# A change to a kernel

A Trainium2 kernel in raw Bass. Each change is traced through the code before it is run; then its result is given, and at the end why.

## The inputs

From the reference program:

~~~python
D_MODEL = 1024
BATCH = 1
SEQ = 512
DEPTH = 2
CTX_LEN = 256
GRID_W = 64
MIX_W = D_MODEL
FOURIER_W = MIX_W // 4
FOURIER_GROUPS = 4
FOURIER_GD = FOURIER_W // FOURIER_GROUPS
POOL_W = MIX_W // 4
POOL_WINDOWS = (2, 4, 8, 16)
POOL_GD = POOL_W // len(POOL_WINDOWS)
ATTN_W = MIX_W - FOURIER_W - POOL_W
QK_DIM = 64
V_DIM = 2 * QK_DIM
N_HEADS = ATTN_W // V_DIM
QK_W = N_HEADS * 2 * QK_DIM
Q_BLOCK = 128
ROPE_THETA = 10000.0
EPS = 1e-6
A_OFF = 0
B_OFF = A_OFF + FOURIER_W
Q_OFF = B_OFF + POOL_W
K_OFF = Q_OFF + QK_W
V_OFF = K_OFF + QK_W
G_OFF = V_OFF + ATTN_W
IN_W = G_OFF + MIX_W
HEAD_DIM = 128
RET_HEADS = D_MODEL // (2 * HEAD_DIM)
RET_DK = HEAD_DIM
RET_DV = HEAD_DIM
HGRN_HEADS = D_MODEL // (2 * HEAD_DIM)
HGRN_DK = HEAD_DIM
HGRN_DV = HEAD_DIM
RET_WIDTH = RET_HEADS * RET_DV
HGRN_WIDTH = HGRN_HEADS * HGRN_DV
MIX_WIDTH = RET_WIDTH + HGRN_WIDTH
RET_QK_W = RET_HEADS * RET_DK
HGRN_QK_W = HGRN_HEADS * HGRN_DK
IN_COLS = sum(SPLIT_SIZES)
D_FF = 2816
def setup_inputs(seed=0):
    out = dict(first_inputs(seed))
    for name, value in second_inputs(seed + 1).items():
        if name != "x":
            out[name + "_2"] = value
    return out
def setup_inputs(seed=0):
    import zlib
    import numpy as np
    out = dict(_drawn_inputs(seed))
    spreads = {}
    factors = {'norm_g': 3.99,
     'qk_norm_g': 8.0,
     'lam_vecs': 4.487,
     'subln_g': 7.383,
     'ret_norm_w_2': 26.189,
     'hgrn_norm_w_2': 27.146,
     'hgrn_lb_logits_2': 8.0,
     'norm1_w_2': 6.784,
     'norm2_w_2': 7.677,
     'ada_b_2': 3.791,
     'conv_b_2': 47.022,
     'final_norm_w_2': 7.33}
    for name, (base, spread) in spreads.items():
        noise = np.random.default_rng([zlib.crc32(name.encode()), seed]).standard_normal(out[name].shape)
        drawn = base * np.exp(spread * noise) if base else spread * noise
        out[name] = jnp.asarray(drawn.astype(out[name].dtype))
    for name, factor in factors.items():
        out[name] = (out[name] * factor).astype(out[name].dtype)
    return out
~~~

## The kernel

This version passes the check below. Parts that the changes do not touch are left out, as marked.

~~~python
import math
from collections import namedtuple
import numpy as np
import concourse.bass as bass
from concourse import mybir
F32 = mybir.dt.float32
F32R = mybir.dt.float32r
BF16 = mybir.dt.bfloat16
I32 = mybir.dt.int32
ALU = mybir.AluOpType
ACT = mybir.ActivationFunctionType
AX = mybir.AxisListType.X
P = 128
D = 1024
KT = D // P
TX = 512
TC = 256
TA = TX + TC
# ... lines 19 to 21 left out
HEADS = 4
FF = 2816
FFH = FF // P // 2
LEVELS = (1, 2, 4, 8, 16, 32, 64)
# ... lines 26 to 29 left out
X_, C_ = slice(0, TX), slice(TX, TA)
HALVES = (slice(0, QK), slice(QK, P))
LENGTHS = (((0, TX), (TX, TC)), ((0, TX),))
# ... lines 33 to 36 left out
SH1, SC1, G1, SH2, SC2, G2 = range(0, 48, 8)
# ... lines 38 to 41 left out
    at, places = 0, {}
# ... lines 43 to 68 left out
def tables():
# ... lines 70 to 73 left out
    half = np.kron(np.eye(2), np.ones((QK, QK)))
# ... lines 75 to 85 left out
    square = ["ident", "ones", "ones_half", "rot_axial", "dft_c", "dft_ns"]
# ... lines 87 to 122 left out
    for half in LEVELS:
# ... lines 124 to 128 left out
SIGNALS = """
# ... lines 130 to 134 left out
    mod_landed0 mod_landed1 mod_done
# ... lines 136 to 142 stand in the diff
    gate_curved
# ... lines 144 to 159 left out
SPAN = (TA, TX)
def unit(l, h, q):
    return l * HEADS * QUERIES[0] + h * QUERIES[l] + q
class Kernel:
    def __init__(self, nc, dram):
        self.nc, self.dram = nc, dram
        self.sem = Signals(*(nc.alloc_semaphore(name) for name in SIGNALS))
# ... lines 167 to 177 left out
    def place(self, name, shape, dt=F32, at=None):
        size = 4
        for n in shape[1:]:
            size *= n
        t = self.nc.alloc_sbuf_tensor_at(name, shape, dt, offset=self.top if at is None else at)
        if at is None:
            self.top += (size + 31) // 32 * 32
        return t
    def place_shared(self):
        self.top = 16640
        self.xT = self.place("xT", [P, KT, TA])
# ... lines 189 to 192 left out
        self.mod1 = self.place("mod1", [P, 2, 2, 24])
        self.mod2 = self.place("mod2", [P, 96])
        self.act_c = self.place("act_c", [P, 16])
        self.eps = self.place("eps", [P, 1])
        self.small = self.place("small", [P, 64])
        self.roots = self.place("inverse_roots", [P, 48])
        self.ssq = self.place("summed_squares", [P, TA])
        self.lower = self.top
        self.ps = self.nc.alloc_psum_tensor("ps", [P, 8, 512], F32)
    def place_first(self):
        low = self.lower
        self.h_hi = self.place("h_hi", [P, KT, TA], F32R)
        self.h_lo = self.place("h_lo", [P, KT, TA], F32R)
        self.lamv = self.place("lamv", [P, 2, 4, QK], at=low + 8192)
        self.lam_products = self.place("lam_products", [P, 2, 2, QK], at=low + 12288)
        self.first_mod_rows = [self.place(f"first_mod_rows{b}", [P, MOD_COLS], at=low + 14336 + 2048 * b)
                               for b in (0, 1)]
# ... lines 210 to 214 left out
        self.wblk = self.place("group_weights", [P, 2, 2, 2, P])
# ... lines 216 to 232 left out
        self.norm_h = [self.place(f"norm_h{b}", [P, TA], at=scratch + (3 + b) * 3072) for b in range(3)]
        self.square = self.place("square", [P, TA], at=scratch + 6 * 3072)
# ... lines 235 to 238 left out
        self.conditions = self.place("conditions", [P, 2, D])
        self.f_cw = self.place("f_cw", [P, 2, 2, P])
# ... lines 241 to 249 left out
    def place_second(self):
        self.top = self.lower
        self.h2 = [self.place(f"h_second_{n}", [P, KT, TX], F32R) for n in ("hi", "lo")]
        self.ring.append(tuple([self.place(f"w_{kind}_second{j}", [P, SLOT], dt) for j in (0, 1)]
                               for kind, dt in (("raw", F32), ("hi", F32R), ("lo", F32R))))
# ... lines 255 to 261 stand in the diff
        self.g_q = self.place("g_query", [P, HEADS * TX])
# ... lines 263 to 280 left out
        self.square2 = self.place("square_second", [P, TX], at=gates + 12288)
        self.final_y = self.place("final", [P, KT, TX], at=base)
# ... lines 283 to 288 stand in the diff
    def modulation(self, l, first, n=1):
        return self.mod2[:, 48 * l + first:48 * l + first + n]
    def banks(self, b, n):
        return self.ps[:, :, :].rearrange("p b n -> p (b n)")[:, b * 512:b * 512 + n]
    def column(self, name, k=0, n=1):
        return self.cols[:, self.col[name] + k:self.col[name] + k + n]
    def weight_tile(self, name, l, n, first=0, k=KT):
        return self.dram[name][l].rearrange("(k p) n -> p k n", p=P)[:, first:first + k, n * P:(n + 1) * P]
    def plan_tiles(self):
        self.tiles, self.stage_tiles, s = [], {}, self.sem
# ... lines 299 to 306 left out
        for l in (0, 1):
            bank = 1
            for n in (*range(TILE_Q), *heads, *range(TILE_G, TILE_G + KT)):
# ... lines 310 to 316 stand in the diff
                add(("out", l), n, KT, 0, self.weight_tile("w_out", l, n), mixed, parts, "v")
        for l in (0, 1):
            heads = [tile + r for r in range(HEADS) for tile in (RQ, RK, RV)]
            for i, n in enumerate((*range(HF, HI), *range(HQ, HF), *range(HI, HG), *heads, *range(RG, HQ), *range(HG, 32))):
                add(("in2", l), n, KT, 1, self.weight_tile("w_in_2", l, n), h2, only_x(i % 2), "a")
            for n in range(8):
                add(("out2", l), n, KT, 1, self.weight_tile("w_out_2", l, n), mixed2, only_x(n % 2), "v")
# ... lines 324 to 326 left out
                        add(("ffn", l, half), i, KT, 1, self.weight_tile(name, l, half * FFH + i), h2, only_x(j), "v")
                for n in range(8):
                    add(("down", l, half), n, FFH, 1, self.weight_tile("w_down_2", l, n, half * FFH, FFH), act,
                        only_x(n % 2), "v")
# ... lines 331 to 348 left out
        second = self.stage_tiles["in2", 0][0]
# ... lines 350 to 359 left out
    def plan_chunks(self):
        self.chunks, self.chunks_done = {}, {}
        done, turns, landed, last = 0, {}, [0, 0], {}
# ... lines 363 to 376 left out
        def second(stage, i):
            nonlocal n
            place = ("in", "out", "in2", "ffn").index(stage[0])
            beside(stage, i, place, self.dram["ada_w_turned"][n // 48, n % 48 * P:(n % 48 + 1) * P, :],
                   3 if place < 2 else 2 + place + 2 * stage[1],
                   [((1, 1, 0, 0)[place], self.mod2[:, n:n + 1], self.column("ada_b_2", n))])
            n += 1
        early = [(0, 16 + c) for c in range(8)] + [(1, c) for c in range(16)]
        for i, (l, c) in enumerate(early):
            first(*((("in", 0), i + 1) if i < 20 else (("out", 0), i - 19)), l, c, (0, 1))
        for i in range(1, 21):
            if i <= 8:
# ... lines 389 to 402 stand in the diff
    instruction.then_inc(k.sem.vector_step, 1)
    k.vector_steps += 1
    k.nc.vector.wait_ge(k.sem.vector_step, k.vector_steps)
# ... lines 406 to 410 left out
def round_tile(k, u):
    raw, hi, _ = k.buffers[u]
    k.nc.scalar.wait_ge(*k.landed[u])
    if u >= 2:
        k.nc.scalar.wait_ge(k.sem.weight_used, u - 1)
    k.nc.scalar.activation(hi, raw, ACT.Copy).then_inc(k.sem.weight_rounded, 1)
def split_tile(k, u):
    raw, hi, lo = k.buffers[u]
    k.nc.gpsimd.wait_ge(k.sem.weight_rounded, u + 1)
    k.nc.gpsimd.tensor_tensor(lo, raw, hi.bitcast(F32), ALU.subtract).then_inc(k.sem.weight_split, 1)
def multiply_rows(k, u, p, rows, ready=None, after=None):
    t, tensor = k.tiles[u], k.nc.tensor
    _, hi, lo = k.buffers[u]
    bank, first, count = t.parts[p]
    if rows[0] == 0:
        tensor.wait_ge(k.sem.weight_split, u + 1)
        if k.bank_free[u][p]:
            tensor.wait_ge(*k.bank_free[u][p])
    for q in rows:
        if ready:
            ready(q)
        cut = slice(q * P, (q + 1) * P)
        for n, (w, x) in enumerate(((hi, t.pair[0]), (hi, t.pair[1]), (lo, t.pair[0]))):
            last = tensor.matmul(k.ps[:, bank, 0:count], w[:, cut], x[q][:, first:first + count],
                                 start=(q == 0 and n == 0), stop=(q == t.k - 1 and n == 2))
        if q == t.k - 1:
            last.then_inc(k.part_done[u][p][0], 1)
        if after:
            after(q)
# ... lines 440 to 463 stand in the diff
        if evacuate:
            evacuate(u)
# ... lines 466 to 473 stand in the diff
def load_chunks(k, stage, i):
    for c in k.chunks.get((stage, i), ()):
# ... lines 476 to 481 left out
def sum_chunk(k, c):
    vector, (conditions, w, products) = k.nc.vector, k.mod_places[c.place]
    vector.wait_ge(k.sem.condition_ready, c.conditions)
    vector.wait_ge(*c.landed)
    for n, (v, out, bias) in enumerate(c.outs):
        if c.done + n:
            vector.wait_ge(k.sem.mod_done, c.done + n)
        vector.tensor_tensor_reduce(out=products[:, :], in0=w[c.buffer][:, :], in1=conditions[:, v, :], scale=1.0,
                                    scalar=bias, op0=ALU.mult, op1=ALU.add, accum_out=out).then_inc(k.sem.mod_done, 1)
# ... lines 491 to 493 left out
def scalar_load_condition(k, place, v, which, done=0):
    if done:
        k.nc.scalar.wait_ge(k.sem.mod_done, done)
    k.nc.scalar.dma_start(k.mod_places[place][0][:, v, :], k.dram["conditions"][which:which + 1, :].broadcast_to(
        [P, D])).then_inc(k.sem.condition_landed, 16)
def silu_conditions(k, place, earlier, rows):
    k.nc.scalar.wait_ge(k.sem.condition_landed, 16 * (earlier + len(rows)))
# ... lines 501 to 524 stand in the diff
        n = 3 * call + q // 3 + 1
        if q % 3:
            k.nc.tensor.wait_ge(k.sem.h_low_g, 5 * call + q - q // 3)
        else:
            k.nc.tensor.wait_ge(k.sem.h_low_v, n)
    return ready
def norm_invert(k, call, t):
    vector, roots = k.nc.vector, k.roots[:, 0:t // P]
    vector.wait_ge(k.sem.norm_rooted, call + 1)
# ... lines 534 to 547 stand in the diff
            vector.wait_ge(s.modulated, 8 * call + q - 2)
        vector.tensor_tensor(tmp[q % 3][:, 0:t], k.xT[:, q, 0:t], rstd, ALU.mult).then_inc(s.normed, 1)
    def modulate(q):
        if gains and q % 4 == 0:
            gains(q // 4)
        vector.wait_ge(s.normed, 8 * call + q + 1)
        if q >= 3:
            if (q - 3) % 3:
                vector.wait_ge(s.h_low_g, 5 * call + (q - 3) - (q - 3) // 3)
            else:
                vector.wait_ge(s.h_low_v, 3 * call + (q - 3) // 3 + 1)
        for first, count, gain, shift in segments:
# ... lines 560 to 578 left out
def norm_scalar(k, call, t, segments, tmp, pair, gains=None):
# ... lines 580 to 585 left out
        for first, count, gain, shift in segments:
# ... lines 587 to 592 left out
def norm_gpsimd(k, call, t, h, pair, middle=None):
    s, gpsimd = k.sem, k.nc.gpsimd
    for q in range(KT):
        if middle and q == 3:
            middle()
        if q % 3:
            gpsimd.wait_ge(s.modulated, 8 * call + q + 1)
            gpsimd.wait_ge(s.h_high, 8 * call + q + 1)
            gpsimd.tensor_tensor(pair[1][:, q, 0:t], h[q % 3][:, 0:t], pair[0][:, q, 0:t].bitcast(F32),
                                 ALU.subtract).then_inc(s.h_low_g, 1)
# ... lines 603 to 628 left out
def place_of(k, i, cut=slice(0, TA)):
    return k.proj[:, i, cut]
def key_place(k, h, cut=slice(0, TA)):
    return k.proj[:, 4 + 3 * h, cut]
def query_place(k, h, cut=slice(0, TA)):
    return k.proj[:, 5 + 3 * h, cut]
# ... lines 635 to 648 stand in the diff
        pool_tensor(k, l, s - 23)
    attention_tensor(k, l, s)
    h, r = head_at(s, 21, 12)
    if h is not None:
        rope_tensor(k, l, h, r)
    norm_heads_tensor(k, l, s)
    for h, j in scored_at(l, s):
        score_tensor(k, l, h, j)
def fourier_tensor(k, l, s):
    n, tensor = k.sem, k.nc.tensor
    if s == 3:
# ... lines 660 to 666 stand in the diff
        g = (6, 9).index(s)
        tensor.wait_ge(*k.evacuated[k.stage_tiles["in", l][g]])
        for q in range(SPAN[l] // P):
            last = tensor.transpose(k.banks(5 - 2 * g, TA)[:, q * P:(q + 1) * P], place_of(k, g, slice(q * P, (q + 1) * P)),
# ... lines 671 to 707 left out
    n, tensor, (first, length, g) = k.sem, k.nc.tensor, pool_parts(l)[m]
# ... lines 709 to 713 left out
    n, tensor, at, own = k.sem, k.nc.tensor, HEADS * l + h, k.stage_tiles["in", l]
# ... lines 715 to 755 left out
def score_tensor(k, l, h, j):
    n, tensor, at = k.sem, k.nc.tensor, unit(l, h, j)
    first, count = keys_of(j)
    cut = slice(j * P, (j + 1) * P)
# ... lines 760 to 769 left out
    def view(piece):
        _, bank, column, b, w = piece
# ... lines 772 to 777 left out
        own = HALVES[piece[0]]
# ... lines 779 to 794 left out
        at, (first, count) = unit(l, h, j), keys_of(j)
# ... lines 796 to 804 left out
        at, (first, count) = unit(l, h, j), keys_of(j)
# ... lines 806 to 820 left out
        at = s - spread
# ... lines 822 to 833 left out
        at = 6 * (h % 2) + c
        last = tensor.matmul(k.ps[:, 7, at:at + 1], k.head_sq[h % 2][:, c * P:(c + 1) * P], k.ones[:, 0:1], start=True,
                             stop=True)
    last.then_inc(n.head_summed, 1)
def spread_first_head(k, l, h, p, bank):
    n, tensor, (first, count) = k.sem, k.nc.tensor, LENGTHS[l][p]
# ... lines 840 to 843 left out
        at = 6 * (h % 2) + first // P + c
        last = tensor.matmul(k.ps[:, bank, c * P:(c + 1) * P], k.head_roots[:, at:at + 1].broadcast_to([P, P]), k.ident,
                             start=True, stop=True)
    last.then_inc(n.head_spread, 1)
def first_scalar(k, l):
    own = k.stage_tiles["in", l]
    for s in range(STEPS):
        i = s // 4
        if s % 4 == 2 and len(k.tiles[own[i]].parts) == 2:
            first_evacuate(k, l, i, 0)
# ... lines 854 to 860 stand in the diff
            silu_conditions(k, 0, 2, (1,))
# ... lines 862 to 875 left out
def first_evacuate(k, l, i, p):
    n, scalar, u = k.sem, k.nc.scalar, k.stage_tiles["in", l][i]
    t = k.tiles[u]
    bank, first, count = t.parts[p]
    product, cut = k.ps[:, bank, 0:count], slice(first, first + count)
# ... lines 881 to 890 left out
    else:
        h, kind = divmod(i - 4, 3)
        at = HEADS * l + h
        if kind == 2:
            scalar.activation(place_of(k, i, cut), product, ACT.Copy).then_inc(n.evacuated_a, 1)
        else:
# ... lines 897 to 902 left out
            scalar.activation(place_of(k, i, cut), product, ACT.Copy,
                              scale=k.column("qk_norm_g", 2 * l + 1 - kind)).then_inc(n.evacuated_a, 1)
def fourier_scalar(k, l, s):
# ... lines 906 to 912 stand in the diff
        scalar.wait_ge(n.f_turned, 2 * l + g + 1)
        scalar.activation(k.f_tok[:, 0:SPAN[l] // P, g, :], k.banks(5 - 2 * g, SPAN[l]).rearrange("p (q n) -> p q n", n=P),
                          ACT.Copy).then_inc(n.f_copied, 1)
    if 11 <= s < 15:
        g, c = divmod(s - 11, 2)
        scalar.wait_ge(n.f_mixed, f_moves(l) + s - 10)
        scalar.activation(k.f_bx[:, g, c, :], k.ps[:, (2, 5, 6, 3)[s - 11], :], ACT.Copy).then_inc(n.f_moved, 1)
    if s in (16, 17):
        g = s - 16
        scalar.wait_ge(n.f_product, 4 * l + g + 1)
        scalar.activation(place_of(k, g, X_), k.ps[:, (4, 2)[g], :], ACT.Copy).then_inc(n.f_stored, 1)
# ... lines 924 to 936 left out
    n, scalar, (first, length, g) = k.sem, k.nc.scalar, pool_parts(l)[m]
# ... lines 938 to 941 left out
    n, scalar, at = k.sem, k.nc.scalar, HEADS * l + h
    if r in (0, 5):
        j = (0, 5).index(r)
        count = 2 * (TA, SPAN[l])[j] // P
# ... lines 946 to 959 left out
    n, scalar, at = k.sem, k.nc.scalar, HEADS * l + h
# ... lines 961 to 977 left out
        at = unit(l, h, j)
# ... lines 979 to 982 left out
        at, (first, count) = unit(l, h, j), keys_of(j)
# ... lines 984 to 989 left out
        at, (first, count) = unit(l, h, j), keys_of(j)
# ... lines 991 to 999 left out
    for g, (heads, squared, _, rooted, _) in enumerate(HEAD_GROUPS):
# ... lines 1001 to 1015 left out
def root_first_heads(k, l, g):
    n, scalar = k.sem, k.nc.scalar
    scalar.wait_ge(n.head_varied, first_groups(l) + g + 1)
    roots = roots_of_group(k, g)
# ... lines 1020 to 1027 left out
    own = k.stage_tiles["in", l]
# ... lines 1029 to 1053 left out
def gate_vector(k, l, i, p):
    n, vector, u = k.sem, k.nc.vector, k.stage_tiles["in", l][i]
    bank, first, count = k.tiles[u].parts[p]
    vector.wait_ge(n.gate_curved, KT * parts_of(0) * l + parts_of(l) * (i - 16) + p + 1)
    place = place_of(k, GATE_AT[i - 16], slice(first, first + count))
    vector.scalar_tensor_tensor(place, place, 1.0, k.ps[:, bank, 0:count], ALU.add, ALU.mult).then_inc(n.evacuated_v, 1)
def pool_vector(k, l, m):
# ... lines 1061 to 1063 left out
    first, length, g = pool_parts(l)[m]
    cut, edge = slice(first, first + length), 16
    low, high, whole = slice(0, 64), slice(64, P), slice(0, P)
# ... lines 1067 to 1074 left out
    sums = [(1, 0, -1, 0, 7, whole), (2, 1, -1, 1, 6, high if g == 0 else whole)]
# ... lines 1076 to 1088 left out
        last = vector.tensor_tensor(mean[rows, g, cut], mean[rows, g, cut], pad[rows, 0, edge:edge + length], ALU.subtract)
# ... lines 1090 to 1093 left out
    n, vector, at = k.sem, k.nc.vector, HEADS * l + h
# ... lines 1095 to 1098 left out
        count = 2 * SPAN[l] // P
# ... lines 1100 to 1107 left out
        place, sines = (key_place, query_place)[j](k, h, X_), k.ssq[:, X_]
# ... lines 1109 to 1116 left out
        first, count = LENGTHS[0][j]
        place = key_place(k, h, slice(first, first + count))
# ... lines 1119 to 1122 left out
    n, vector, at, t = k.sem, k.nc.vector, HEADS * l + h, SPAN[l]
# ... lines 1124 to 1140 left out
    n, vector, at = k.sem, k.nc.vector, unit(l, h, j)
# ... lines 1142 to 1148 left out
    n, vector, at = k.sem, k.nc.vector, unit(l, h, j)
    count = keys_of(j)[1]
# ... lines 1151 to 1163 left out
        at = s - spread
# ... lines 1165 to 1170 left out
        totals, at = k.first_sums[:, h, 0:blocks], 6 * (h % 2)
        settle_vector(k, vector.scalar_tensor_tensor(k.head_eps[:, at:at + blocks], totals, EPS, totals, ALU.mult, ALU.mult))
        last = vector.scalar_tensor_tensor(k.head_roots[:, at:at + blocks], k.ps[:, 7, at:at + blocks], 1.0 / P,
                                           k.head_eps[:, at:at + blocks], ALU.mult, ALU.add)
    last.then_inc(n.head_varied, 1)
def invert_first_heads(k, l, g):
    n, vector, roots = k.sem, k.nc.vector, roots_of_group(k, g)
    vector.wait_ge(n.head_rooted, first_groups(l) + g + 1)
    vector.reciprocal(roots, roots).then_inc(n.head_inverted, 1)
def scale_first_head(k, l, h, p, bank):
    n, vector, (first, count) = k.sem, k.nc.vector, LENGTHS[l][p]
    vector.wait_ge(n.head_spread, spread_place(l, h, p) + 1)
    value = query_place(k, h, slice(first, first + count))
    vector.scalar_tensor_tensor(value, value, k.small[:, 8 + l:9 + l], k.ps[:, bank, 0:count], ALU.mult, ALU.mult).then_inc(
        n.head_scaled, 1)
def gate_row(k, l, row):
    n, vector, t, u = k.sem, k.nc.vector, SPAN[l], k.stage_tiles["in", l][16 + row]
# ... lines 1188 to 1195 left out
def first_gpsimd(k, l):
# ... lines 1197 to 1203 stand in the diff
            prepare_gpsimd(k, l, h, own[s // 4] + 2, KT * l + max(0, (s - 66) // 4))
# ... lines 1205 to 1207 left out
    n, gpsimd, at = k.sem, k.nc.gpsimd, HEADS * l + h
# ... lines 1209 to 1213 left out
        own = HALVES[m]
# ... lines 1215 to 1223 left out
def first_out_tensor(k, l):
    n, own = k.sem, k.stage_tiles["out", l]
    parts = range(parts_of(l))
    def ready(q):
        k.nc.tensor.wait_ge(n.row_low, KT * l + q + 1)
# ... lines 1229 to 1242 left out
    own = k.stage_tiles["out", l]
# ... lines 1244 to 1250 left out
def first_out_vector(k, l):
    vary_first_heads(k, l, 2, (3,))
    invert_first_heads(k, l, 2)
    for p in range(parts_of(l)):
# ... lines 1255 to 1261 stand in the diff
    rest_of_row(k, l, KT - 1)
    k.nc.gpsimd.wait_ge(*k.evacuated[own[0] - 1])
    for i, u in enumerate(own):
# ... lines 1265 to 1267 left out
def start_sync(k):
# ... lines 1269 to 1273 left out
    for half in (0, 1):
        rows = slice(half * KT // 2, (half + 1) * KT // 2)
        sync.dma_start(k.xT[:, rows, :], dram["tokens"][:, rows, :]).then_inc((s.x_landed0, s.x_landed1)[half], 16)
# ... lines 1277 to 1292 left out
def first_mod_tensor(k, half):
# ... lines 1294 to 1304 left out
    for j in (2 * half, 2 * half + 1):
# ... lines 1306 to 1312 stand in the diff
    s, scalar = k.sem, k.nc.scalar
    for j in (2 * half, 2 * half + 1):
# ... lines 1315 to 1317 left out
        scalar.activation(k.first_mod_rows[j % 2][0:2, :], k.ps[0:2, 6 + j % 2, :], ACT.Copy).then_inc(
            s.first_mod_copied, 1)
def first_mod_vector(k, half):
    s, vector = k.sem, k.nc.vector
    vector.wait_ge(s.first_mod_turned, 2 * half + 2)
    for v in (0, 1):
# ... lines 1324 to 1330 stand in the diff
    vector.wait_ge(s.norm_gain_ready, 2 * half + 2)
def start_scalar(k):
    s, scalar = k.sem, k.nc.scalar
    scalar.wait_ge(s.columns_landed, 16)
    scalar.activation(k.act_c[:, :], k.column("c", 0, 16), ACT.Silu).then_inc(s.conditions_ready, 1)
    scalar.wait_ge(s.lam_dots, 1)
    scalar.activation(k.small[:, 2:6], k.small[:, 2:6], ACT.Exp).then_inc(s.lam_exp, 1)
    first_mod_scalar(k, 0)
    scalar.wait_ge(s.eps_set, 1)
def start_vector(k):
# ... lines 1341 to 1343 left out
    vector.memset(k.eps[:, :], EPS).then_inc(s.eps_set, 1)
# ... lines 1345 to 1351 left out
    for l in range(2):
# ... lines 1353 to 1359 stand in the diff
                                           dots[:, 2 * l:2 * l + 1], ALU.add, ALU.subtract)
    last.then_inc(s.lam_ready, 1)
def first_norm_segments(k, l):
    return [(0, TX, k.norm_gain[:, l, 0, :], k.mod1[:, l, 0, 0:8]),
            (TX, TC, k.norm_gain[:, l, 1, :], k.mod1[:, l, 1, 0:8])]
def first_norm_gain(k, l, first, n):
    s, vector = k.sem, k.nc.vector
    for v in range(2):
        vector.scalar_tensor_tensor(k.norm_gain[:, l, v, first:first + n], k.mod1[:, l, v, 8 + first:8 + first + n], 1.0,
                                    k.column("norm_g", 8 * l + first, n), ALU.add, ALU.mult).then_inc(s.norm_gain_ready, 1)
def first_sync(k, l):
    s, sync, own = k.sem, k.nc.sync, k.stage_tiles["in", l]
# ... lines 1372 to 1379 left out
def first_residual(k, l):
    def evacuate(u):
        t, vector, whole = k.tiles[u], k.nc.vector, slice(0, SPAN[l])
        for v, (bank, first, count) in enumerate(t.parts):
            x = k.xT[:, t.n, first:first + count]
            vector.wait_ge(*k.part_done[u][v])
# ... lines 1386 to 1392 stand in the diff
    lg, e = k.column("hgrn_lb_logits_2", 0, 8), k.small[:, 16:24]
    mx, tot = k.small[:, 24:28], k.small[:, 28:32]
    settle_vector(k, vector.tensor_tensor(mx, lg[:, 0:4], lg[:, 4:8], ALU.max))
    for l in range(2):
        last = vector.tensor_tensor(e[:, 4 * l:4 * l + 4], lg[:, 4 * l:4 * l + 4], mx, ALU.subtract)
    last.then_inc(s.bound_max, 1)
    vector.wait_ge(s.bound_exp, 1)
    settle_vector(k, vector.tensor_tensor(tot, e[:, 0:4], e[:, 4:8], ALU.add))
    settle_vector(k, vector.reciprocal(tot, tot))
    for l in range(2):
        last = vector.tensor_tensor(e[:, 4 * l:4 * l + 4], e[:, 4 * l:4 * l + 4], tot, ALU.mult)
    settle_vector(k, last)
    settle_vector(k, vector.tensor_tensor(mx, e[:, 0:4], e[:, 4:8], ALU.add))
    vector.tensor_tensor(k.bounds[:, 0, :], e[:, 0:4], e[:, 0:4], ALU.subtract)
    vector.tensor_tensor(k.bounds[:, 1, :], mx, e[:, 0:4], ALU.subtract).then_inc(s.bounds_ready, 1)
def bounds_scalar(k):
    scalar = k.nc.scalar
    scalar.wait_ge(k.sem.bound_max, 1)
    scalar.activation(k.small[:, 16:24], k.small[:, 16:24], ACT.Exp).then_inc(k.sem.bound_exp, 1)
def layer_vectors(k, l, j):
    s, vector = k.sem, k.nc.vector
    vector.wait_ge(s.mod_done, k.chunks_done[((("out", 1), ("in2", 0)), (("ffn", 0, 1), ("in2", 1)))[l][j]])
    vector.scalar_tensor_tensor(k.gains2[:, 8 * j:8 * j + 8], k.modulation(l, (SC1, SC2)[j], 8), 1.0,
                                k.column(("norm1_w_2", "norm2_w_2")[j], 8 * l, 8), ALU.add, ALU.mult).then_inc(
        s.layer_vectors_ready, 1)
    if j == 0:
        vector.wait_ge(s.bounds_ready, 1)
        settle_vector(k, vector.tensor_scalar(k.keep, k.bounds[:, l, :], -1.0, 1.0, ALU.mult, ALU.add))
    vector.wait_ge(s.layer_vectors_ready, 2 * l + j + 1)
# ... lines 1422 to 1430 left out
def second_residual(k, l, gate, squares):
    def evacuate(u):
        t, vector = k.tiles[u], k.nc.vector
        x = k.xT[:, t.n, X_]
        vector.wait_ge(k.sem.weight_used, u + 1)
        vector.scalar_tensor_tensor(x, k.ps[:, t.parts[0][0], :], k.modulation(l, gate + t.n), x, ALU.mult,
# ... lines 1437 to 1443 stand in the diff
def level_bank(j):
    return 2 + 2 * (j % 2)
def right_half(x, half):
# ... lines 1447 to 1455 stand in the diff
        tensor.wait_ge(s.g_key, at + HEADS)
# ... lines 1457 to 1501 left out
def mixer_tensor_end(k, l, i):
    s, tensor, at = k.sem, k.nc.tensor, HEADS * l
    if 9 <= i < 16:
        j = i - 9
        half, bank = LEVELS[j], level_bank(j)
# ... lines 1507 to 1570 left out
        last = tensor.matmul(k.ps[:, 2, 4 * n + q:4 * n + q + 1], square_place(k, n)[:, q * P:(q + 1) * P], k.ones[:, 0:1],
                             start=True, stop=True)
# ... lines 1573 to 1579 left out
        last = tensor.matmul(k.ps[:, 3 + n % 3, q * P:(q + 1) * P], k.roots[:, 4 * n + q:4 * n + q + 1].broadcast_to([P, P]),
                             k.ident, start=True, stop=True)
# ... lines 1582 to 1589 left out
    return (n + HEADS) % (2 * HEADS)
# ... lines 1591 to 1597 stand in the diff
            scalar_load_condition(k, 2, 0, 2)
# ... lines 1599 to 1602 left out
def mixer_evacuate(k, l, i):
    s, scalar, u = k.sem, k.nc.scalar, k.stage_tiles["in2", l][i]
    t, at = k.tiles[u], HEADS * l
# ... lines 1606 to 1684 left out
def mixer_ready(k, l):
    def ready(q):
        k.nc.tensor.wait_ge(k.sem.m_high, 8 * l + q + 1)
        k.nc.tensor.wait_ge(k.sem.head_low, 8 * l + q + 1)
    return ready
def mixer_vector(k, l):
# ... lines 1691 to 1693 left out
    for i in range(len(own)):
# ... lines 1695 to 1712 left out
        if i in (23, 27):
            group = (23, 27).index(i)
            vector.wait_ge(s.m_rooted, 2 * l + group + 1)
            roots = k.roots[:, 16 * group:16 * group + 16]
# ... lines 1717 to 1811 left out
def ffn_scalar(k, l, half):
    s, scalar = k.sem, k.nc.scalar
    def evacuate(u):
        i = k.tiles[u].n
        if u % 2 == 0:
            scalar.wait_ge(s.weight_used, u + 1)
            if i:
                scalar.wait_ge(*k.evacuated[u - 1])
            scalar.activation(k.conv[:, :], k.ps[:, 0, :], ACT.Identity, bias=k.column("conv_b_2", 22 * l + half * FFH + i),
                              scale=k.column("conv_w_2", 66 * l + 44 + half * FFH + i)).then_inc(s.conv_linear, 1)
        else:
# ... lines 1823 to 1828 stand in the diff
        i = k.tiles[u].n
        n = (2 * l + half) * FFH + i + 1
# ... lines 1831 to 1837 left out
        else:
# ... lines 1839 to 1843 left out
            vector.tensor_tensor(k.act_lo[:, i, :], k.actf[:, :], k.act_hi[:, i, :].bitcast(F32),
                                 ALU.subtract).then_inc(s.ffn_low, 1)
    return evacuate
def final_vector(k):
# ... lines 1848 to 1854 stand in the diff
    for q in range(0, KT, 2):
        sync.wait_ge(s.final_scaled, q + 2)
        sync.dma_start(k.dram["out"][:, q:q + 2, :], k.final_y[:, q:q + 2, :]).then_inc(s.out_stored, 16)
    sync.wait_ge(s.out_stored, 16 * KT // 2)
def first_tile(k, stage):
    return k.stage_tiles[stage][0]
def tensor_program(k):
# ... lines 1862 to 1868 left out
    for l in range(2):
        norm_tensor(k, 2 + 2 * l, TX)
        mixer_tensor(k, l, norm_ready(k, 2 + 2 * l))
# ... lines 1872 to 1880 stand in the diff
    start_vector(k)
    for l in range(2):
        t = SPAN[l]
        if l:
            vector.wait_ge(k.sem.mod_done, k.chunks_done["in", 0])
            first_norm_gain(k, 1, 0, KT)
# ... lines 1887 to 1908 stand in the diff
    start_scalar(k)
    def gains(half):
# ... lines 1911 to 1953 stand in the diff
# ... lines 1954 to 1981 left out
~~~

## The check

Each version is built for the chip and then run in the instruction-level simulator with its race detector on. The run must end, and the outputs must be finite and agree with the reference within bounds. A version can fail by a data race, a semaphore race, a deadlock, NaN or inf, wrong values, a read of memory that it has not written, or a refusal by the build. The simulator fills memory that was never written with NaN and refuses most reads of bytes that still belong to an earlier tile. The race detector takes semaphore waits and drains, with what follows from them, as order. Queue order serves between TensorE's matmuls and transposes, except in the row-tile case below; on another engine it does not order a compute instruction's write after an earlier compute instruction's read, whatever the distance. It also counts as data races, when nothing orders them, two engines on one PSUM bank and 32-partition quadrant, reads included; two matmuls from different row tiles of one tiling mode into one bank and quadrant; and two Pool instructions in which different Q7 cores both read or both write the same 16 partitions, the cores being counted from each operand's start partition. A wait on an engine's compute instruction covers its earlier compute instructions. Most reads of SBUF or PSUM bytes last written under another tensor's name are refused, padding included.

## Change 1, to the kernel above

~~~diff
--- before.py
+++ after.py
@@ -136,7 +136,7 @@
     vector_step scalar_step
     eps_set conditions_ready lam_dots lam_exp lam_ready
     first_mod_product first_mod_copied first_mod_turned norm_gain_ready
-    squares_summed norm_summed norm_rooted norm_inverted norm_spread normed modulated h_high h_low_v h_low_g
+    squares_summed last_squared norm_summed norm_rooted norm_inverted norm_spread normed modulated h_high h_low_v h_low_g
     f_fold f_folded f_turned f_copied f_mixed f_moved f_product f_stored
     pool_mean pool_product pool_stored
     qk_summed qk_rooted qk_inverted k_widened k_spread k_scaled qk_turned qk_roped v_turned v_copied
@@ -255,7 +255,6 @@
         self.rope2 = self.place("rope_half", [P, 2, TX])
         self.decay = self.place("decay", [P, HEADS, TX])
         self.masks = self.place("level_masks", [P, P + QK * len(LEVELS)], I32)
-        self.bounds = self.place("lower_bounds", [P, 2, HEADS])
         base = self.top
         self.f, self.key, self.g_diag = (self.place(f"g_{n}", [P, HEADS * TX]) for n in ("decay", "key", "scores"))
         self.g_v = self.place("g_value", [P, HEADS, 4, P])
@@ -283,6 +282,7 @@
         for tag, at in (("mixer", gates), ("ffn", gates + 16384)):
             self.mod_places.append(self.place_mods(tag, at + 4096, 2, self.place(f"conditions_{tag}", [P, 1, D], at=at)))
         self.gains2, self.keep = self.small[:, 32:48], self.small[:, 48:52]
+        self.bounds = self.small[:, 52:60].rearrange("p (l h) -> p l h", l=2)
     def place_mods(self, tag, at, buffers, conditions):
         return (conditions, [self.place(f"mod_w_{tag}{j}", [P, D], at=at + 4096 * j) for j in range(buffers)],
                 self.place(f"mod_products_{tag}", [P, D], BF16, at=at + 4096 * buffers))
@@ -310,7 +310,7 @@
                 parts = []
                 for first, count in LENGTHS[0 if TILE_K <= n < TILE_G else l]:
                     bank = 1 - bank
-                    parts.append((bank, first, count))
+                    parts.append(((7, 2)[bank] if l == 0 and n == 1 else bank, first, count))
                 add(("in", l), n, KT, 0, self.weight_tile("w_in", l, n), h, parts, "v" if n >= TILE_G else "a")
             for n in range(8):
                 parts = [(4 * (n % 2) + p, *cut) for p, cut in enumerate(LENGTHS[l])]
@@ -389,14 +389,14 @@
                 first(("in", 1), i, 1, 15 + i, (0,))
             else:
                 second(("in", 1), i)
-        for i in range(1, 8):
+        for i in range(1, 7):
             second(("out", 1), i)
         for l in (0, 1):
-            for i in range(24):
-                second(("in2", l), max(i, 3))
+            for i in sorted([*range(3, 24), *((13,) if l == 0 else (9, 13, 17))]):
+                second(("in2", l), i)
             for half in (0, 1):
-                for i in sorted([*range(4, 22, 2), *((5, 9, 13) if l == 0 and half else ())]):
-                    if n < (96 if l else 64):
+                for i in sorted([*range(4, 22, 2), *(() if l else (5, 9, 13))]):
+                    if n < 96:
                         second(("ffn", l, half), i)
         assert n == 96, n
 def settle_vector(k, instruction):
@@ -440,24 +440,33 @@
 def multiply_tile(k, u, ready=None, after=None):
     for p in range(len(k.tiles[u].parts)):
         multiply_rows(k, u, p, range(k.tiles[u].k), ready, after)
+def multiply_pair(k, u, ready):
+    for q in range(k.tiles[u].k):
+        for v in (u, u + 1):
+            for p in range(len(k.tiles[v].parts)):
+                multiply_rows(k, v, p, (q,), ready)
 def linear_sync(k, stage):
     for u in k.stage_tiles[stage]:
         load_tile(k, u)
-def linear_gpsimd(k, stage, then):
+def linear_gpsimd(k, stage, then, first=0):
     own = k.stage_tiles[stage]
     for i, u in enumerate(own):
-        if u != own[-1] or then:
+        if i >= first and (u != own[-1] or then):
             split_tile(k, u + 1)
         if i == 1:
             k.nc.gpsimd.wait_ge(*k.evacuated[own[0]])
         load_chunks(k, stage, i + 1)
-def linear_tensor(k, stage, ready=None):
-    for i, u in enumerate(k.stage_tiles[stage]):
-        multiply_tile(k, u, ready if i == 0 else None)
-def linear_scalar(k, stage, then, evacuate=None, conditions=None):
+def linear_tensor(k, stage, ready=None, pair=False):
+    own = k.stage_tiles[stage]
+    if pair:
+        multiply_pair(k, own[0], ready)
+    for i, u in enumerate(own):
+        if i >= (2 if pair else 0):
+            multiply_tile(k, u, ready if i == 0 else None)
+def linear_scalar(k, stage, then, evacuate=None, conditions=None, first=0):
     own = k.stage_tiles[stage]
     for i, u in enumerate(own):
-        if u != own[-1] or then:
+        if i >= first and (u != own[-1] or then):
             round_tile(k, u + 1)
         if conditions and i == 3:
             silu_conditions(k, *conditions, (0,))
@@ -466,8 +475,11 @@
         if conditions and i == 1:
             k.nc.scalar.wait_ge(k.sem.weight_used, own[0] + 1)
             scalar_load_condition(k, conditions[0], 0, 2)
-def linear_vector(k, stage, evacuate=None):
-    for i, u in enumerate(k.stage_tiles[stage]):
+def linear_vector(k, stage, evacuate=None, last=None):
+    own = k.stage_tiles[stage]
+    for i, u in enumerate(own):
+        if last and u == own[-1]:
+            last()
         if evacuate:
             evacuate(u)
         sum_chunks(k, stage, i)
@@ -501,24 +513,37 @@
     for v in rows:
         row = k.mod_places[place][0][:, v, :]
         k.nc.scalar.activation(row, row, ACT.Silu).then_inc(k.sem.condition_ready, 1)
-def add_squares(k, x, cut, square, last):
+def add_squares(k, x, cut, square, n):
     vector = k.nc.vector
-    settle_vector(k, vector.tensor_tensor(square, x, x, ALU.mult))
+    squared = vector.tensor_tensor(square, x, x, ALU.mult)
+    if n == KT - 1 and cut == X_:
+        squared.then_inc(k.sem.last_squared, 1)
+        return
+    settle_vector(k, squared)
     added = vector.tensor_tensor(k.ssq[:, cut], k.ssq[:, cut], square, ALU.add)
-    if last:
+    if n == (KT - 2 if cut == X_ else KT - 1):
         added.then_inc(k.sem.squares_summed, 1)
     else:
         settle_vector(k, added)
+def norm_sums(k, t):
+    return k.ps[:, 6, 0:t // P] if t > TX else k.ps[:, 2:6, 0]
+def spread_roots(k, t):
+    return k.banks(4, t) if t > TX else k.banks(6, t)
 def norm_tensor(k, call, t):
-    s, tensor = k.sem, k.nc.tensor
+    s, tensor, sums = k.sem, k.nc.tensor, norm_sums(k, t)
     tensor.wait_ge(s.squares_summed, call + 1)
+    apart = t == TX
     for q in range(t // P):
-        last = tensor.matmul(k.ps[:, 6, q:q + 1], k.ssq[:, q * P:(q + 1) * P], k.ones[:, 0:1], start=True, stop=True)
+        last = tensor.matmul(sums[:, q:q + 1], k.ssq[:, q * P:(q + 1) * P], k.ones[:, 0:1], start=True, stop=not apart)
+    if apart:
+        tensor.wait_ge(s.last_squared, call - 1)
+        for q in range(t // P):
+            last = tensor.matmul(sums[:, q:q + 1], k.square2[:, q * P:(q + 1) * P], k.ones[:, 0:1], start=False, stop=True)
     last.then_inc(s.norm_summed, 1)
     tensor.wait_ge(s.norm_inverted, call + 1)
     for q in range(t // P):
         over = k.roots[:, q:q + 1].broadcast_to([P, P])
-        last = tensor.matmul(k.banks(4, t)[:, q * P:(q + 1) * P], over, k.ident, start=True, stop=True)
+        last = tensor.matmul(spread_roots(k, t)[:, q * P:(q + 1) * P], over, k.ident, start=True, stop=True)
     last.then_inc(s.norm_spread, 1)
 def norm_ready(k, call):
     def ready(q):
@@ -534,14 +559,15 @@
     vector.reciprocal(roots, roots).then_inc(k.sem.norm_inverted, 1)
 def norm_root(k, call, t):
     scalar = k.nc.scalar
+    scalar.activation(k.small[:, 60:61], k.eps[:, 0:1], ACT.Sqrt)
     scalar.wait_ge(k.sem.norm_summed, call + 1)
-    scalar.activation(k.roots[:, 0:t // P], k.ps[:, 6, 0:t // P], ACT.Sqrt, bias=k.eps[:, 0:1],
+    scalar.activation(k.roots[:, 0:t // P], norm_sums(k, t), ACT.Sqrt, bias=k.eps[:, 0:1],
                       scale=1.0 / D).then_inc(k.sem.norm_rooted, 1)
 def norm_vector(k, call, t, segments, tmp, h, pair, gains=None):
     s, vector = k.sem, k.nc.vector
     norm_invert(k, call, t)
     vector.wait_ge(s.norm_spread, call + 1)
-    rstd = k.banks(4, t)
+    rstd = spread_roots(k, t)
     def scale(q):
         if q >= 3:
             vector.wait_ge(s.h_high, 8 * call + q - 2)
@@ -635,14 +661,20 @@
 def value_blocks(k, h):
     return k.proj[:, 6 + 3 * h, :].rearrange("p (c n) -> p c n", n=P)
 def first_tensor(k, l, ready):
+    multiply_pair(k, k.stage_tiles["in", l][0], ready)
+    for s in range(6):
+        first_products(k, l, s)
     for i, u in enumerate(k.stage_tiles["in", l]):
+        if i < 2:
+            continue
         both = len(k.tiles[u].parts) == 2
         for p in range(len(k.tiles[u].parts)):
             def side(q):
                 point = POINTS[0 if both else 1].get((p, q))
                 if point is not None:
-                    first_products(k, l, 4 * i + point)
-            multiply_rows(k, u, p, range(KT), ready if i == p == 0 else None, side)
+                    for s in (6, 7, 8) if i == 2 and point == 0 else (4 * i + point,):
+                        first_products(k, l, s)
+            multiply_rows(k, u, p, range(KT), None, side)
 def first_products(k, l, s):
     fourier_tensor(k, l, s)
     if 23 <= s < 27:
@@ -660,7 +692,7 @@
         tensor.wait_ge(n.group_weights_landed, 16)
         for g in range(2):
             for c, m in enumerate((k.dft_c, k.dft_ns)):
-                last = tensor.matmul(k.ps[:, 2, (2 * g + c) * P:(2 * g + c + 1) * P], m, k.wblk[:, l, 1, g, :],
+                last = tensor.matmul(k.ps[:, 3, (2 * g + c) * P:(2 * g + c + 1) * P], m, k.wblk[:, l, 1, g, :],
                                      start=True, stop=True)
         last.then_inc(n.f_fold, 1)
     if s in (6, 9):
@@ -854,7 +886,8 @@
         if s % 4 == 0:
             if s:
                 first_evacuate(k, l, i - 1, len(k.tiles[own[i - 1]].parts) - 1)
-            round_tile(k, own[i] + 1)
+            if i:
+                round_tile(k, own[i] + 1)
         if l and s == 6:
             scalar_load_condition(k, 0, 1, 2, k.chunks_done["out", 0])
         if l and s == 14:
@@ -906,7 +939,7 @@
     n, scalar = k.sem, k.nc.scalar
     if s == 3:
         scalar.wait_ge(n.f_fold, l + 1)
-        scalar.activation(k.f_cw[:, :, :, :].rearrange("p g s n -> p (g s n)"), k.ps[:, 2, :], ACT.Copy).then_inc(
+        scalar.activation(k.f_cw[:, :, :, :].rearrange("p g s n -> p (g s n)"), k.ps[:, 3, :], ACT.Copy).then_inc(
             n.f_folded, 1)
     if s in (6, 9):
         g = (6, 9).index(s)
@@ -1197,7 +1230,8 @@
     own = k.stage_tiles["in", l]
     for s in range(STEPS):
         if s % 4 == 0:
-            split_tile(k, own[s // 4] + 1)
+            if s:
+                split_tile(k, own[s // 4] + 1)
             load_chunks(k, ("in", l), s // 4)
         h, r = head_at(s, 27, 16)
         if h is not None and r == 0:
@@ -1255,7 +1289,7 @@
         scale_first_head(k, l, 3, p, 2 + p)
     gate_row(k, l, KT - 1)
     settle_vector(k, k.nc.vector.memset(k.ssq[:, 0:SPAN[l]], 0.0))
-    linear_vector(k, ("out", l), first_residual(k, l))
+    linear_vector(k, ("out", l), first_residual(k, l), (lambda: layer_vectors(k, 0, 0)) if l else None)
 def first_out_gpsimd(k, l):
     own = k.stage_tiles["out", l]
     split_tile(k, own[1])
@@ -1306,7 +1340,7 @@
         tensor.wait_ge(s.first_mod_copied, j + 1)
         for q in range(per):
             at = 2 * (j * per + q)
-            last = tensor.matmul(k.ps[:, half, at:at + 2], k.first_mod_rows[j % 2][0:2, q * P:(q + 1) * P],
+            last = tensor.matmul(k.ps[:, 2 + half, at:at + 2], k.first_mod_rows[j % 2][0:2, q * P:(q + 1) * P],
                                  k.ident[0:2, 0:2], start=True, stop=True)
         last.then_inc(s.first_mod_turned, 1)
 def first_mod_scalar(k, half):
@@ -1324,7 +1358,7 @@
         for which in (0, 1):
             at = 8 * which + 4 * half
             bank = 16 * half + 8 * which + v
-            last = vector.tensor_tensor(k.mod1[:, 0, v, at:at + 4], k.ps[:, half, bank:bank + 8:2],
+            last = vector.tensor_tensor(k.mod1[:, 0, v, at:at + 4], k.ps[:, 2 + half, bank:bank + 8:2],
                                         k.column("b_mod", at, 4), ALU.add)
     settle_vector(k, last)
     first_norm_gain(k, 0, 4 * half, 4)
@@ -1353,7 +1387,7 @@
         vector.tensor_scalar(sub_gain[:, l:l + 1], k.column("subln_g", l), 1.0 - init[l], None, ALU.mult)
     for q in range(KT):
         vector.wait_ge((s.x_landed0, s.x_landed1)[q // 4], 16)
-        add_squares(k, k.xT[:, q, :], slice(0, TA), k.square[:, :], q == KT - 1)
+        add_squares(k, k.xT[:, q, :], slice(0, TA), k.square[:, :], q)
     vector.wait_ge(s.lam_exp, 1)
     for l in range(2):
         last = vector.scalar_tensor_tensor(lam[:, l:l + 1], dots[:, 2 * l + 1:2 * l + 2], -init[l],
@@ -1386,7 +1420,7 @@
             vector.scalar_tensor_tensor(x, k.ps[:, bank, 0:count], k.mod1[:, l, v, 16 + t.n:17 + t.n], x, ALU.mult,
                                         ALU.add).then_inc(k.sem.evacuated_v, 1)
         vector.wait_ge(*k.evacuated[u])
-        add_squares(k, k.xT[:, t.n, whole], whole, k.square[:, whole], t.n == KT - 1)
+        add_squares(k, k.xT[:, t.n, whole], whole, (k.square if l == 0 else k.square2)[:, whole], t.n)
     return evacuate
 def bounds_vector(k):
     s, vector = k.sem, k.nc.vector
@@ -1437,7 +1471,7 @@
                                     ALU.add).then_inc(k.sem.evacuated_v, 1)
         if squares:
             vector.wait_ge(*k.evacuated[u])
-            add_squares(k, x, X_, k.square2[:, :], t.n == KT - 1)
+            add_squares(k, x, X_, k.square2[:, :], t.n)
     return evacuate
 G_COLS = HEADS * TX
 LAST = len(LEVELS)
@@ -1447,9 +1481,11 @@
     return x.rearrange("p (b t) -> p b t", t=2 * half)[:, :, half:]
 def mixer_tensor(k, l, ready):
     own = k.stage_tiles["in2", l]
+    multiply_pair(k, own[0], ready)
     for i, u in enumerate(own):
-        multiply_tile(k, u, ready if i == 0 else None, lambda q: q == 3 and mixer_tensor_middle(k, l, i))
-        mixer_tensor_end(k, l, i)
+        if i >= 2:
+            multiply_tile(k, u, None, lambda q: q == 3 and mixer_tensor_middle(k, l, i))
+            mixer_tensor_end(k, l, i)
 def mixer_tensor_middle(k, l, i):
     s, tensor, own, at = k.sem, k.nc.tensor, k.stage_tiles["in2", l], HEADS * l
     if i == 8:
@@ -1591,7 +1627,8 @@
 def mixer_scalar(k, l):
     own = k.stage_tiles["in2", l]
     for i, u in enumerate(own):
-        round_tile(k, u + 1)
+        if i:
+            round_tile(k, u + 1)
         mixer_scalar_products(k, l, i)
         mixer_evacuate(k, l, i)
         if i == 0:
@@ -1823,6 +1860,10 @@
             scalar.wait_ge(*k.evacuated[u - 1])
             scalar.activation(k.conv[:, :], k.conv[:, :], ACT.Silu).then_inc(s.conv_silu, 1)
     return evacuate
+def ffn_ready(k, l, half):
+    def ready(q):
+        k.nc.tensor.wait_ge(k.sem.ffn_low, (2 * l + half) * FFH + q + 1)
+    return ready
 def ffn_vector(k, l, half):
     s, vector = k.sem, k.nc.vector
     def evacuate(u):
@@ -1848,7 +1889,7 @@
     s, vector = k.sem, k.nc.vector
     vector.wait_ge(s.norm_spread, 7)
     for q in range(KT):
-        vector.scalar_tensor_tensor(k.final_y[:, q, :], k.xT[:, q, X_], k.column("final_norm_w_2", q), k.banks(4, TX),
+        vector.scalar_tensor_tensor(k.final_y[:, q, :], k.xT[:, q, X_], k.column("final_norm_w_2", q), spread_roots(k, TX),
                                     ALU.mult, ALU.mult).then_inc(s.final_scaled, 1)
 def final_sync(k):
     s, sync = k.sem, k.nc.sync
@@ -1872,9 +1913,8 @@
         linear_tensor(k, ("out2", l), mixer_ready(k, l))
         norm_tensor(k, 3 + 2 * l, TX)
         for half in (0, 1):
-            linear_tensor(k, ("ffn", l, half), norm_ready(k, 3 + 2 * l) if half == 0 else None)
-            k.nc.tensor.wait_ge(k.sem.ffn_low, (2 * l + half + 1) * FFH)
-            linear_tensor(k, ("down", l, half))
+            linear_tensor(k, ("ffn", l, half), norm_ready(k, 3 + 2 * l) if half == 0 else None, half == 0)
+            linear_tensor(k, ("down", l, half), ffn_ready(k, l, half))
     norm_tensor(k, 6, TX)
 def vector_program(k):
     vector = k.nc.vector
@@ -1887,22 +1927,22 @@
             vector.wait_ge(k.sem.norm_gain_ready, 6)
         norm_vector(k, l, TA, first_norm_segments(k, l), k.norm_tmp, k.norm_h, (k.h_hi, k.h_lo),
                     None if l else lambda half: first_mod_vector(k, half))
+        if l == 0:
+            bounds_vector(k)
         first_vector(k, l)
         first_out_vector(k, l)
-    bounds_vector(k)
     for l in range(2):
-        layer_vectors(k, l, 0)
         norm_vector(k, 2 + 2 * l, TX, second_norm_segments(k, l, 0), k.norm_tmp2, k.norm_h2, k.h2)
         mixer_vector(k, l)
         settle_vector(k, vector.memset(k.ssq[:, X_], 0.0))
-        linear_vector(k, ("out2", l), second_residual(k, l, G1, True))
-        layer_vectors(k, l, 1)
+        linear_vector(k, ("out2", l), second_residual(k, l, G1, True), lambda: layer_vectors(k, l, 1))
         norm_vector(k, 3 + 2 * l, TX, second_norm_segments(k, l, 1), k.norm_tmp2, k.norm_h2, k.h2)
         for half in (0, 1):
             linear_vector(k, ("ffn", l, half), ffn_vector(k, l, half))
             if half:
                 settle_vector(k, vector.memset(k.ssq[:, X_], 0.0))
-            linear_vector(k, ("down", l, half), second_residual(k, l, G2, half == 1))
+            linear_vector(k, ("down", l, half), second_residual(k, l, G2, half == 1),
+                          (lambda: layer_vectors(k, 1, 0)) if l == 0 and half else None)
     norm_invert(k, 6, TX)
     final_vector(k)
 def scalar_program(k):
@@ -1911,43 +1951,54 @@
         if half:
             first_mod_scalar(k, 1)
             round_tile(k, 0)
+            round_tile(k, 1)
         k.nc.scalar.wait_ge(k.sem.norm_gain_ready, 2 * half + 2)
     for l in range(2):
         t = SPAN[l]
         if l:
+            round_tile(k, first_tile(k, ("in", 1)) + 1)
             k.nc.scalar.wait_ge(k.sem.norm_gain_ready, 6)
         norm_scalar(k, l, TA, first_norm_segments(k, l), k.norm_tmp, (k.h_hi, k.h_lo), None if l else gains)
         if l == 0:
             silu_conditions(k, 0, 0, (0, 1))
+            bounds_scalar(k)
         first_scalar(k, l)
         first_out_scalar(k, l)
-    bounds_scalar(k)
     for l in range(2):
         round_tile(k, first_tile(k, ("in2", l)))
+        round_tile(k, first_tile(k, ("in2", l)) + 1)
         k.nc.scalar.wait_ge(k.sem.layer_vectors_ready, 2 * l + 1)
         norm_scalar(k, 2 + 2 * l, TX, second_norm_segments(k, l, 0), k.norm_tmp2, k.h2)
         k.heads_before = 8 * l
         mixer_scalar(k, l)
         linear_scalar(k, ("out2", l), True)
+        round_tile(k, first_tile(k, ("ffn", l, 0)) + 1)
         k.nc.scalar.wait_ge(k.sem.layer_vectors_ready, 2 * l + 2)
         norm_scalar(k, 3 + 2 * l, TX, second_norm_segments(k, l, 1), k.norm_tmp2, k.h2)
         for half in (0, 1):
-            linear_scalar(k, ("ffn", l, half), True, ffn_scalar(k, l, half), None if half else (3, 4 + 2 * l))
+            linear_scalar(k, ("ffn", l, half), True, ffn_scalar(k, l, half), None if half else (3, 4 + 2 * l), 1 - half)
             linear_scalar(k, ("down", l, half), half == 0)
     norm_root(k, 6, TX)
+def split_first_tiles(k):
+    split_tile(k, 0)
+    split_tile(k, 1)
 def gpsimd_program(k):
     for l in range(2):
-        norm_gpsimd(k, l, TA, k.norm_h, (k.h_hi, k.h_lo), None if l else lambda: split_tile(k, 0))
+        if l:
+            split_tile(k, first_tile(k, ("in", 1)) + 1)
+        norm_gpsimd(k, l, TA, k.norm_h, (k.h_hi, k.h_lo), None if l else lambda: split_first_tiles(k))
         first_gpsimd(k, l)
         first_out_gpsimd(k, l)
     for l in range(2):
         split_tile(k, first_tile(k, ("in2", l)))
+        split_tile(k, first_tile(k, ("in2", l)) + 1)
         norm_gpsimd(k, 2 + 2 * l, TX, k.norm_h2, k.h2)
-        linear_gpsimd(k, ("in2", l), True)
+        linear_gpsimd(k, ("in2", l), True, 1)
         linear_gpsimd(k, ("out2", l), True)
+        split_tile(k, first_tile(k, ("ffn", l, 0)) + 1)
         norm_gpsimd(k, 3 + 2 * l, TX, k.norm_h2, k.h2)
         for half in (0, 1):
-            linear_gpsimd(k, ("ffn", l, half), True)
+            linear_gpsimd(k, ("ffn", l, half), True, 1 - half)
             linear_gpsimd(k, ("down", l, half), half == 0)
 def sync_program(k):
     sync = k.nc.sync
~~~

### Trace

**Step 1. Hunks in order.**
- SIGNALS gains `last_squared`.
- `lower_bounds` loses its own place; `bounds` becomes `small[:, 52:60]`.
- ("in",0) tile 1 moves from banks 0,1 to banks 7,2.
- Chunk plan: out 1 gets i = 1..6; in2 and ffn lists change.
- `multiply_pair` interleaves two tiles row by row; `linear_*` gain `first`, `pair` and `last`.
- `add_squares` takes `n`. For 512 columns the last square is not added, only signalled, and `squares_summed` rises at n = 6.
- `norm_sums`: bank 6 for 768 columns, banks 2..5 column 0 for 512. `spread_roots`: banks 4,5 or bank 6.
- `norm_root` adds a Sqrt of `eps` into `small[:, 60:61]`.
- `first_tensor` runs the pair, then products 0..5. The f_fold bank goes from 2 to 3, and first_mod_turned from `half` to `2 + half`.
- Rounds and splits of each stage's second tile move earlier. `layer_vectors` moves before a stage's last evacuation, and the bounds work moves into layer 0.
- Out 1 squares go to `square2`. `ffn_ready` replaces one wait.

**Step 2. Chunk count.** The `in` 1 branch shown gives `second` i = 9..20, which is 12 chunks. Out 1 adds 6, so n = 18, and `layer_vectors(0,0)` needs modulation columns up to 15. In2 0 adds 21 + 1, so n = 40; `layer_vectors(0,1)` needs up to 39. The two ffn halves add 12 each, so n = 64; `layer_vectors(1,0)` needs column 63. In2 1 adds 24, so n = 88; SC2 of layer 1 ends at 87. Ffn 1,0 adds 8 of its 9 under `if n < 96`. The assertion at 96 holds, and each gain has its columns in time.

**Step 3. `last` against the chunk sums.** In `linear_vector`, `last()` runs at the final tile, before its evacuation. Out 1's final chunk is at i = 6, summed in the trip before. So the `mod_done` wait in `layer_vectors(0,0)` asks only for sums already issued on the same queue. No hang.

**Step 4. `multiply_pair`.** For in 0, tile 0 holds banks 0,1 and tile 1 banks 7,2, so four groups are open in four banks. At q = 0 each does `start=True`; at q = 7 the increments come as tile 0 part 0, part 1, then tile 1. That is the old order of increments. In2 and ffn pairs use banks 0 and 1. No `has_written` clash.

Does the second tile have its weights? `round_tile(u + 1)` asks `weight_used` for u, which is the last tile of the stage before, already issued. The matching `split_tile` comes before the norm on gpsimd. No cycle appears.

**Step 5. Bank 2 and bank 7 at the start.** first_mod products use banks 6,7, and TensorE itself waits `first_mod_copied` before turning. Bank 2 holds turned half 0, which VectorE reads before `first_norm_gain`. The pair's `ready(0)` waits on the low halves, which follow modulation, which follows that gain. Bank 3, turned half 1, is read before the gain of rows 4..7, which q = 7 needs; f_fold into bank 3 comes after the pair.

**Step 6. f_fold in bank 3 against the transposes at s = 9.** These use `k.banks(5 - 2 * g, TA)` with g... here `g` is reassigned by `g = (6, 9).index(s)`, so s = 9 writes banks 3 and 4. ScalarE reads bank 3 at s = 3. The transposes wait on `k.evacuated` of tile 1, whose last evacuation ScalarE issues at s = 8, after the copy. A wait on an engine's compute instruction covers its earlier compute instructions, so this closes.

**Step 7. `norm_sums` for 512 columns, groups.** q = 0..3 go to banks 2, 3, 4, 5, column 0. Each bank has one `start=True` and one later `start=False`. The Trainium skill's PSUM page says `first_mm` clears the bits of the whole bank; one group per bank makes that harmless here. The accumulation itself is right.

**Step 8. Who else uses banks 2..5 when those sums are written?** For calls 3 to 6 the previous stage is out2 or down, with `only_x(n % 2)`, whose one argument picks bank 0 or 1; `only_x` itself is left out. Call 2 follows out 1. Its tiles have

`parts = [(4 * (n % 2) + p, *cut) for p, cut in enumerate(LENGTHS[l])]`

With l = 1, LENGTHS[1] has one part, so n = 6 is in bank 0 and n = 7 in bank 4. Bank 4 is q = 2 of the sums.

**Step 9. Is VectorE's read of bank 4 ordered before the sum matmul?** VectorE in out 1, n = 6: evacuate, square, add, then `added.then_inc(k.sem.squares_summed, 1)` since `cut == X_` and n = KT - 2. Then `sum_chunks`, then `layer_vectors(0,0)` with several settles, then n = 7: wait `part_done`, and `scalar_tensor_tensor(x, k.ps[:, bank, 0:count], ...)` reading bank 4, all 512 columns.

Count of `squares_summed`: start 1, out 0 gives 2 (768 columns, at n = 7), out 1 gives 3 at n = 6. TensorE in call 2: `wait_ge(s.squares_summed, 3)`, satisfied before VectorE touches tile 7. Then the matmul with `start=True` writes `sums[:, 2:3]`, bank 4 column 0, all 128 partitions.

The next wait, `last_squared` for 1, stands after this first loop, so it protects only the second batch. Before the change, `squares_summed` rose after n = 7's evacuation, and the sums sat in bank 6.

**Step 10. Could another wait close it?** TensorE's own tile 7 matmul precedes in queue order, but that orders only TensorE. `norm_tensor` has no wait on `evacuated` of tile 7. The body of `first_out_tensor` after `ready` and the call lines in `tensor_program` are partly left out; nothing printed places such a wait there. The pair's waits come after `norm_tensor`. So a TensorE write and a VectorE read of bank 4, the same quadrants, are unordered. Column 0 is even the same bytes: tile 7's column 0 can be replaced by a sum before VectorE takes it.

**Step 11. Remaining places.** `square2` at `gates + 12288` shares its start with mixer products (`gates + 4096 + 8192`). TensorE's read ends before `norm_spread`, which VectorE awaits before in2's products. `spread_roots` in bank 6 at call 2 meets no printed reader. `ffn_ready` asks (2l + half)·11 + q + 1, rising one per row and reaching the old total at q = 10. The Sqrt of `eps` reads a column written at the start, behind `eps_set`. The use of `small` 16..31 and 52..60 in left-out code is not visible.

**Step 12. Weighing.** The chunk counts, pair banks and moved rounds hold. The bank 4 clash in call 2 lies on the sole path and does not depend on the data: the first sum batch is released by tile 6's squares while tile 7 still sits in bank 4. Wrong values could follow, but the detector should report the unordered accesses first. The forecast is a data race on PSUM bank 4 between the norm's sum matmul and the last residual evacuation of out 1.

Verdict before the run: it fails with a data race (chance of passing: 5 in 100).

### Result

The version failed with a data race.

~~~text
PsumBankConflict: PSUM bank conflict (core 0): DVE READ(ps) and the earlier PE WRITE(ps) both use PSUM bank 4, partitions 0-31, and nothing orders them: the earlier instruction is PE instruction #3641 and engine DVE is only synchronized with PE instructions through #3638.
Prior Instruction I-6077 :  PE Matmult out=[dt.float32@ps_set+2048:[[4096, 128], [512, 1]]] in=[dt.float32@squares_50_set+128:[[768, 128], [1, 1]], dt.float32@summed_squares_58_set+256:[[768, 128], [1, 128]]] start_tensor_calc=True stop_tensor_calc=False tile_size=(128, 128) tile_position=(0, 0) 
Current Instruction I-16452 : DVE TensorScalarPtr wait:S[weight_used]>=64 out=[dt.float32@xT_49_set+5376:[[6144, 128], [1, 512]]] in=[dt.float32@ps_set+2048:[[4096, 128], [1, 512]], dt.float32@mod1_52_set+71:[[96, 128], [1, 1]], dt.float32@xT_49_set+5376:[[6144, 128], [1, 512]]] op0=AluOpType.mult reverse0=False op1=AluOpType.add reverse1=False apply_transpose=False is_tensor_scalar_addr=False is_scalar_tensor_tensor=True is_tensor_tensor_scan=False negate_second_output=False  update:S[evacuated_v]++1
~~~

## Trying a fix

Steps 8 to 10 found this: PE #3641 is the third sum matmul of call 2, writing bank 4 while the DVE residual I-16452 reads tile 7 there. Before its first batch, TensorE has to wait for tile 7's evacuation; the later printed calls follow stages in banks 0 and 1.

~~~diff
--- before.py
+++ after.py
@@ -534,4 +534,6 @@
     tensor.wait_ge(s.squares_summed, call + 1)
     apart = t == TX
+    if call == 2:
+        tensor.wait_ge(*k.evacuated[k.stage_tiles["out", 1][-1]])
     for q in range(t // P):
         last = tensor.matmul(sums[:, q:q + 1], k.ssq[:, q * P:(q + 1) * P], k.ones[:, 0:1], start=True, stop=not apart)
~~~

The wait orders the read of bank 4 before every sum matmul of call 2, and the last square still enters through PSUM by its own batch. VectorE reaches that evacuation without needing anything from norm_tensor, so no cycle should arise. No count or placement moves. The remaining risk is a later fault in the mixer or FFN that the first stop hid, since left-out code there is unseen; a pass is more likely than not. Chance of passing: 77 in 100.

The patched version passed the check.

The run confirms that the patched version passes, though not on a chip. The added wait cures the fault. It also holds sums 0 and 1, whose banks 2 and 3 tile 7 does not use. In call 2 it gives up the overlap of the first batch with that tile's evacuation; the last square still enters as its own batch. Banks 0 and 1 for the later stages rest on `only_x`, which is left out. Giving tile 7 a bank outside 2 to 5 in `plan_tiles` might be another mend; the lines that set `bank_free` are left out.

## Why change 1 failed

A TensorE write to a PSUM bank has to be ordered after another engine's last read of that bank and quadrant, as the Trainium skill's PSUM page and the check both require. Before the change, `squares_summed` rose after the last tile's squares, and the sums used bank 6. By the same page a chip could be harmed too: an overlap collides, and without one column 0 may be overwritten before it is read.

The trace in hindsight. The forecast was right, and by the true cause. Steps 8 and 9 decided it.

Step 4 is false for ("in", 0) in "The matching `split_tile` comes before the norm on gpsimd": there `split_first_tiles` runs inside it, at q == 3. No cycle follows, since the roundings that `split_first_tiles` awaits need none of gpsimd's rows. Step 1's "each stage's second tile" is too wide: only the "in" and "in2" stages and the first ffn half of each layer move it. Step 9's "several settles" is one `settle_vector` call among plain waits. None of these slips touches the verdict.

Steps 8 and 10 leaned on the unseen `only_x` and out body; the message confirms the missing wait. Step 11 left `small` open and did not ask what `square2` overlays during out 1; the patched version keeps both and passes.

To carry over. When a semaphore is made to rise one tile earlier, list the PSUM banks the late tile still occupies and compare them with every bank the released engine accesses before a wait that covers the late tile's evacuation.
